# Two-layer trunk of gated attention mixers with hi/lo split matmuls

A Trainium2 kernel in Tile, and a series of changes to it. Each change is traced through the code, then its result is given.

The kernel records every step of a two-layer trunk as an `Op` with costs, tokens and buffers, and `Plan.run` then picks an order and an engine and emits the instructions. PE multiplies operands split into a high and a low part, ACT and DVE evacuate PSUM and split, POOL does small elementwise work, and SP issues nearly all the DMAs. In `attend`, each head's biased scores live as fp32 in the buffer `e`; "p hi" and "p lo" write the scaled weights back into `e` as fp16 pairs, and a transposing DMA carries them to `t16`. An op becomes ready only when the ops behind its tokens have been emitted, and buffers of one tag take slots in numbered order. Among ready ops the planned start time, then `key`, then `o.n` decide, and the order of emission fixes which access to overlapping bytes comes first.

## The inputs

The reference program's inputs, by name, type and shape:

~~~text
x: float32 [1, 256, 1024]
norm_gain: float32 [2, 1024]
w_in: float32 [2, 1024, 9808]
forget_bias: float32 [2, 8]
w_branch: float32 [2, 3, 512, 1024]
w_out: float32 [2, 1024, 1024]
final_gain: float32 [1024]
~~~

## The kernel

This version passes the check below. Parts that the changes do not touch are left out, as marked.

~~~python
from contextlib import ExitStack
import numpy as np
import concourse.bass as bass
import concourse.tile as tile
from concourse import mybir
from concourse._compat import with_exitstack
F32 = mybir.dt.float32
F32R = mybir.dt.float32r
F16 = mybir.dt.float16
AF = mybir.ActivationFunctionType
ALU = mybir.AluOpType
L = 2
S = 256
D = 1024
DIN = 9808
W = 512
KC = D // 128
EPS = 1e-6
MASKED = 1e30
FLOOR = -3.0e38
TAKEN = -3.3e38
COL = dict(qa=0, ka=512, va=1024, ga=1536, qb=2048, kb=2560, vb=3072, gb=3584,
           qc=4096, kc=4608, vc=5120, gc=5632, qi=6144, ki=6656, mg=6736)
NR = {"a": 0, "b": 1, "c": 2}
C_ID, C_UT, C_MASK, C_ROPE, C_TOK, C_FB, C_END = 0, 128, 256, 512, 1024, 1088, 1152
ATANH = (2.0, 0.666663146821, 0.400249102795, 0.279606027472, 0.281783350867)
SWAP = list(range(8, 16)) + list(range(0, 8)) + list(range(16, 32))
R_RING = 6
R_RAW = 4
MOVING = {"V": (192, 192), "C": (128, 0), "CK": (384, 384), "O": (128, 128)}
TAIL = {"ACT": 95.0, "DVE": 85.0, "POOL": 0.0, "PE": 0.0, "SP": 0.0}
STEP = 24.0
SPLIT_LEAD = 2.0
P_SCALE = 32768.0
T_ISSUE = 1400.0
T_LAND = 1600.0
AWAY = 500.0
SLACK = {"PE": 0.0, "ACT": 110.0, "DVE": 110.0, "SP": 1500.0}
MARGIN = 200.0
QK_MARGIN = 1000.0
WARM = 12
MTH = 8
NC1 = 4
LAND = 1200.0
X_AT = 4
X1_KEY = -94.7
NORM_KEY = (-50, -46)
W_KEY = (-50, 0.5)
PARTS = ((0, 1), (1, 2), (2, 4), (4, 8))
NB1 = 2
UNIT_ORDER = ((6, 1), (3, 1), (3, 2), (2, 1), (1, 2), (1, 1))
EARLY = 1.5
HT_KEY = (-50, 0.5)
BANKS = ("proj", "s", "t", "o")
def constants(forget_bias):
# ... lines 56 to 64 left out
    ct = np.ones((128, S), np.float32)
    st = np.zeros((128, S), np.float32)
    for b in (0, 64):
        ct[b:b + 8] = cos
        ct[b + 8:b + 16] = cos
        st[b:b + 8] = -sin
        st[b + 8:b + 16] = sin
    c[:, C_ROPE:C_ROPE + 256] = ct
    c[:, C_ROPE + 256:C_ROPE + 512] = st
    for t in range(2):
        cs, sn = cos[:, t * 128:(t + 1) * 128].T, sin[:, t * 128:(t + 1) * 128].T
        c[:, C_TOK + 16 * t:C_TOK + 16 * t + 16] = np.concatenate([cs, cs], 1)
        c[:, C_TOK + 32 + 16 * t:C_TOK + 48 + 16 * t] = np.concatenate([-sn, sn], 1)
    c[:, C_FB:C_FB + 8 * L] = forget_bias.reshape(1, 8 * L)
    return c
SHIFT = {}
CUR = [""]
PLAN_T = [0]
PREV = {}
class Tok:
    def __init__(self):
        self.w, self.r = [], []
class Buf(Tok):
    def __init__(self, tag):
        super().__init__()
        self.tag, self.left, self.slot, self.end = tag, 0, None, 0.0
        self.no, self.last = None, None
class Op:
    __slots__ = ("ways", "deps", "bufs", "new", "key", "n", "out", "need", "eng", "end", "lag", "name", "start",
                 "margin", "port", "half", "done", "quick")
class Plan:
    def __init__(self):
        self.ops, self.tags, self.made, self.taken = [], {}, {}, {}
    def tag(self, name, tiles):
        self.tags[name] = [[0.0, t] for t in tiles]
    def op(self, ways, reads, writes, key, lag=0.0, name="", touch=()):
        o = Op()
        o.ways, o.key, o.lag, o.name, o.margin, o.port, o.half, o.quick = ways, key, lag, name, 0.0, False, False, 0.0
        deps, o.bufs = {}, []
        for t in reads:
            for d in t.w:
                deps[id(d)] = d
        for t in writes:
            for d in t.w + t.r:
                deps[id(d)] = d
        for t in reads:
            t.r.append(o)
        for t in writes:
            t.w, t.r = [o], []
        for t in {id(t): t for t in list(reads) + list(writes) + list(touch)}.values():
            if isinstance(t, Buf):
                if t.no is None:
                    t.no = self.made[t.tag] = self.made.get(t.tag, -1) + 1
                t.left += 1
                o.bufs.append(t)
        o.deps = list(deps.values())
        o.n, o.out, o.need, o.end = len(self.ops), [], 0, None
        o.key += SHIFT.get(o.n, 0.0)
        for d in o.deps:
            if d is not o:
                d.out.append(o)
                o.need += 1
        self.ops.append(o)
        return o
    @staticmethod
    def seen(d, e):
        if d.eng == e == "PE":
            return d.end
        if d.eng == "SP":
            return d.done + d.lag
        return d.done + (1500.0 if e == "SP" else 200.0 if d.eng == "PE" else 79.0 if e == "POOL" else 33.0)
    def run(self, slack):
        free, last = {"SP": 1700.0}, {}
        port = {"DVE": 0.0, "POOL": 0.0}
        ready = [o for o in self.ops if o.need == 0]
        done = 0
        while ready:
            best = {}
            cand = []
            for o in ready:
                t = 0.0
                short = {}
                for b in o.bufs:
                    if b.slot is None:
                        short[b.tag] = short.get(b.tag, 0) + 1
                ok = all(b.slot is not None or b.no < self.taken.get(b.tag, 0) + short[b.tag] for b in o.bufs)
                for g, c in short.items() if ok else ():
                    f = self.tags[g]
                    if len(f) < c:
                        ok = False
                        break
                    t = max(t, sorted(x[0] for x in f)[c - 1])
                if not ok:
                    continue
                bw = None
                for w in o.ways:
                    e = w[0]
                    tt = max(t, free.get(e, 0.0))
                    if e in last and (o.half or last[e].half):
                        tt = max(tt, last[e].done + STEP)
                    for b in o.bufs:
                        if b.last is not None and b.last.eng != e:
                            tt = max(tt, self.seen(b.last, e))
                    for d in o.deps:
                        tt = max(tt, self.seen(d, e) + (0.0 if d.eng == e else o.margin) - o.quick)
                    if e == "POOL" or (e == "DVE" and o.port):
                        tt = max(tt, port["DVE" if e == "POOL" else "POOL"] - 138.0)
                    if bw is None or tt + w[1] + sum(w[3:]) < bw[0] + bw[1][1] + sum(bw[1][3:]):
                        bw = (tt, w)
                cand.append((bw[0], o.key, o.n, o, bw[1]))
                e = bw[1][0]
                if e not in best or bw[0] < best[e]:
                    best[e] = bw[0]
            if not cand:
                raise RuntimeError("plan is stuck: " + ", ".join(o.name for o in ready[:20]))
            e = min(best, key=best.get)
            lim = best[e] + slack.get(e, 0.0)
            t, _, _, o, w = min((c for c in cand if c[4][0] == e and c[0] <= lim), key=lambda c: (c[1], c[2]))
            ready.remove(o)
            for b in o.bufs:
                if b.slot is None:
                    f = self.tags[b.tag]
                    f.sort(key=lambda x: x[0])
                    b.slot = f.pop(0)
                    self.taken[b.tag] = self.taken.get(b.tag, 0) + 1
                    PREV.setdefault(o.n, []).extend(b.slot[2] if len(b.slot) > 2 else [])
            o.eng, o.start, o.end = e, t, t + w[1]
            o.done = o.end + TAIL[e]
            last[e] = o
            free[e] = o.end + (78.0 if e == "POOL" else 0.0)
            if e == "POOL" or (e == "DVE" and o.port):
                port[e] = o.done
            CUR[0] = f"{o.name}|{o.n}"
            w[2]()
            done += 1
            for b in o.bufs:
                if b.tag in BANKS:
                    b.last = o
                b.left -= 1
                b.end = max(b.end, self.seen(o, "SP" if b.tag == "raw" else "ACT"))
                b.users = getattr(b, "users", []) + [o.n]
                if b.left == 0:
                    self.tags[b.tag].append([b.end, b.slot[1], b.users])
            for q in o.out:
                q.need -= 1
                if q.need == 0:
                    ready.append(q)
        assert done == len(self.ops)
        return max(o.done for o in self.ops)
def t_act(n, ps):
    return (51.0 if ps else 94.0) + n / 1.2
def t_dve(n):
    return 68.0 + n / 0.96
def t_dve2(n):
    return 68.0 + n / 1.92
def t_pool(n):
    return 735.0
def t_mm(n):
    return (0.4414 if n < 512 else 0.4506) * n + 0.35
@with_exitstack
def hybrid_trunk(ctx, tc, x, w_in, w_branch, w_out, final_gain, consts, out):
    nc = tc.nc
    PE, ACT, DVE, POOL = nc.tensor, nc.scalar, nc.vector, nc.gpsimd
    pool = ctx.enter_context(tc.tile_pool(name="sb", bufs=1))
    psum = ctx.enter_context(tc.tile_pool(name="ps", bufs=1, space=bass.MemoryType.PSUM))
    ctx.enter_context(tc.manual_schedule())
    plan = Plan()
    def tag(name, n, shape, dt=F32):
        plan.tag(name, [pool.tile(shape, dt, name=f"{name}{i}") for i in range(n)])
    def ptag(name, n):
        plan.tag(name, [psum.tile([128, 512], F32, name=f"{name}{i}") for i in range(n)])
    def T(b):
        return b.slot[1]
    def pe(fn, cost, reads, writes, key, name="", margin=0.0, touch=()):
        o = plan.op([("PE", cost, fn)], reads, writes, key, 0.0, name, touch)
        o.margin = margin
        return o
    def act(fn, n, ps, reads, writes, key, name="", extra=0.0, touch=(), half=False):
        o = plan.op([("ACT", t_act(n, ps) + extra, fn)], reads, writes, key, 0.0, name, touch)
        o.half = half
    def dve(fn, n, reads, writes, key, name="", cost=None, touch=(), port=False, half=False):
        o = plan.op([("DVE", cost or t_dve(n), fn)], reads, writes, key, 0.0, name, touch)
        o.port, o.half = port, half
    def gps(fn, n, reads, writes, key, name="", cost=None):
        return plan.op([("POOL", cost or t_pool(n), fn)], reads, writes, key, 0.0, name)
    def dma(fn, nbytes, reads, writes, key, name="", lag=1900.0):
        return plan.op([("SP", nbytes / 330.0, fn)], reads, writes, key, lag, name)
    wh = [pool.tile([128, 1152], F32R, name=f"wh{i}") for i in range(R_RING)]
    fz = pool.tile([128, 6, 16], F32, name="fz")
    wl = [pool.tile([128, 1152], F32R, name=f"wl{i}") for i in range(R_RING)]
    ncs = pool.tile([128, 2, 8], F32, name="ncs")
    csum = pool.tile([128, 2, 8], F32, name="csum")
    V = [pool.tile([128, 2, 8, 128], F32R, name=f"v{i}") for i in range(2)]
    qs = [[pool.tile([128, S], F32R, name=f"q{p}{i}") for i in range(3)] for p in "hxy"]
    widx = pool.tile([128, 2, 8], F32, name="widx")
    hTh = pool.tile([128, KC, S], F32R, name="hTh")
    hTl = pool.tile([128, KC, S], F32R, name="hTl")
    og = [[pool.tile([128, 4, S], F32R, name=f"og{i}{p}") for p in "hl"] for i in range(2)]
    NBD = 3
    bd = [[pool.tile([128, 2, S], F32R, name=f"bd{i}{p}") for p in "hl"] for i in range(NBD)]
    pts = [pool.tile([128, 2, 768], F32R, name="pt")]
    cst = pool.tile([128, C_END], F32, name="cst")
    ident = cst[:, C_ID:C_ID + 128]
    ut = cst[:, C_UT:C_UT + 128]
    def causal(n):
        return cst[:, C_ROPE - n:C_ROPE]
    tok_t = [cst[:, C_TOK + 32 * i:C_TOK + 32 * i + 32].rearrange("p (t c) -> p t c", t=2) for i in range(2)]
    rope_t = (cst[:, C_ROPE:C_ROPE + 256], cst[:, C_ROPE + 256:C_ROPE + 512])
    ones = pool.tile([128, 128], F32, name="ones")
    xg = pool.tile([128, D + 128], F32, name="xg")
    gT = xg[:, D:D + L * KC].rearrange("p (l k) -> p l k", l=L)
    xs = [xg, pool.tile([128, D], F32, name="x1")]
    tmp6 = pool.tile([128, 1536], F32, name="tmp6")
    acc = pool.tile([128, KC, S], F32, name="acc")
    isc = pool.tile([128, 384], F32, name="isc")
    selb = pool.tile([128, 384], F32, name="selb")
    wf = pool.tile([128, S], F32, name="wf")
    cT = wf[:, :]
    half = pool.tile([128, 1], F32, name="half")
    small = pool.tile([128, 2, 4], F32, name="small")
    fsum = pool.tile([128, 2, 5], F32, name="fsum")
    kt = pool.tile([128, 2, 80], F32, name="kt")
# ... lines 287 to 290 left out
    k_selb = [Tok() for _ in range(2)]
    k_tmp = [Tok() for _ in range(2)]
    k_sq = [[Tok() for _ in range(5)] for _ in range(2)]
    k_x = [[Tok() for _ in range(2)] for _ in range(2)]
    k_ss = [[Tok() for _ in range(3)] for _ in range(2)]
    k_hT = [[[Tok() for _ in range(KC)] for _ in range(2)] for _ in range(2)]
    k_V = [[[Tok() for _ in range(2)] for _ in range(4)] for _ in range(2)]
    k_og = [[[Tok() for _ in range(4)] for _ in range(2)] for _ in range(2)]
    k_acc = [Tok() for _ in range(KC)]
    tag("raw", R_RAW, [128, 2048])
    plan.tag("wh", wh)
    plan.tag("wl", wl)
    plan.tag("qx", qs[1])
    plan.tag("qy", qs[2])
    plan.tag("qh", qs[0])
    plan.tag("pt", pts)
    plan.tag("bd", bd)
    for nm, n, cols, dt in (("rsh", 2, S, F32), ("rr", 3, S, F32),
                            ("th", 1, S, F32), ("g", 2, S, F32), ("e", 2, 960, F32), ("st", 6, 8, F32),
                            ("t16", 2, 768, F16), ("ot", 2, S, F32), ("t8", 3, 8, F32), ("mth", MTH, S, F32)):
        tag(nm, n, [128, cols], dt)
    kr = pool.tile([128, 2, 2, 16], F32, name="kr")
    ptag("proj", 3)
    ptag("s", 2)
    ptag("t", 2)
    ptag("o", 1)
    chunks, pieces = {}, {}
    def shifted(kind):
        at = MOVING[kind]
        return [slice((a - base) % 512 // 4, (a - base) % 512 // 4 + 1024) for a, base in zip(at, (128, 0))]
    def piece(key, ckey, ap, cshape, sel, shape, k, at=(slice(0, 1024), slice(0, 1024))):
# ... lines 322 to 326 left out
            def load():
                c.v = T(c)[:, :ca * cb].rearrange("p (a b) -> p a b", a=ca)
                nc.sync.dma_start(c.v, ap)
# ... lines 330 to 333 left out
        def hi():
            p[0].v = T(p[0])[:, at[0]][:, :a * b].rearrange("p (a b) -> p a b", a=a)
            ACT.activation(p[0].v, sel(c.v), AF.Copy)
        def lo():
            p[1].v = T(p[1])[:, at[1]][:, :a * b].rearrange("p (a b) -> p a b", a=a)
            DVE.tensor_tensor(p[1].v, sel(c.v), p[0].v.bitcast(F32), op=ALU.subtract)
        act(hi, a * b, False, [c], [p[0]], k - SPLIT_LEAD, f"hi {key}")
        dve(lo, a * b, [c, p[0]], [p[1]], k - SPLIT_LEAD, f"lo {key}", port=True)
        return p
    def win_b(l, c0, i, k):
        src = w_in[l][:, c0:c0 + 256].rearrange("(k p) c -> p k c", p=128)
        return piece(("B", l, c0, i), ("B", l, c0), src, [8, 256],
                     lambda r: r[:, :, i * 128:(i + 1) * 128], [8, 128], k)
    def rows_a(kind, w, l, c0, i, k):
        src = w[l][(i // 2) * 512:(i // 2 + 1) * 512, c0:c0 + 512].rearrange("(k p) c -> p k c", p=128)
        a = (i % 2) * 2
        return piece((kind, l, c0, i), (kind, l, c0, i // 2), src, [4, 512], lambda r: r[:, a:a + 2, :], [2, 512], k,
                     shifted("O" if kind == "O" else "V"))
    def wbr(l, n, j, k):
        src = w_branch[l][n][:, (j // 2) * 256:(j // 2 + 1) * 256].rearrange("(k p) c -> p k c", p=128)
        return piece(("Y", l, n, j // 2), ("Y", l, n, j // 2), src, [4, 256], lambda r: r, [4, 256], k)
    def split_to(hi, lo, src, n, ps, reads, wh, wl, key, scale=None, name=""):
        if scale is None:
            act(lambda: ACT.activation(hi(), src(), AF.Copy), n, ps, reads, [wh], key, name)
            dve(lambda: DVE.tensor_tensor(lo(), src(), hi().bitcast(F32), op=ALU.subtract), n,
                reads + [wh], [wl], key, name, port=not ps)
        else:
            act(lambda: ACT.activation(hi(), src(), AF.Copy, scale=scale), n, ps, reads, [wh], key, name)
            dve(lambda: DVE.scalar_tensor_tensor(lo(), src(), scale, hi().bitcast(F32), op0=ALU.mult,
                                                 op1=ALU.subtract), n, reads + [wh], [wl], key, name, port=not ps)
    def mm_ops(o, terms, cost, writes, key, name, first, last):
        n = len(terms)
        def emit():
            for i, (a, b, _) in enumerate(terms):
                PE.matmul(o(), a(), b(), start=first and i == 0, stop=last and i == n - 1)
        reads = list({id(r): r for t in terms for r in t[2]}.values())
        pe(emit, cost * n, reads, writes, key, name)
    units = [0]
    def unit(name):
        units[0] += 1
        return units[0] - 1
# ... lines 375 to 415 left out
    def new_bd():
        b = Buf("bd")
        return b, [[Tok(), Tok(), Tok()] for _ in range(2)]
    HD = D // 2
# ... lines 420 to 434 left out
    def rstd(t, key, early):
        if not early:
            dve(lambda: DVE.scalar_tensor_tensor(small[:, t, 2:3], small[:, t, 0:1], EPS, small[:, t, 1:2], op0=ALU.add,
                                                 op1=ALU.add), 1, [k_ss[t][0], k_ss[t][1]], [k_ss[t][2]], key, "mean", 90.0)
        gps(lambda: POOL.tensor_tensor(small[:, t, 3:4], small[:, t, 2:3], half, op=ALU.pow), 0, [], [k_ss[t][2]],
            key, "rstd", 560.0)
# ... lines 441 to 450 left out
    def norm_to_hT(l, t, key, keys=None):
        early = l == t == 0
        for i in range(2):
            sum_sq(t, i, key, early, l == 0)
        rstd(t, key, early)
        parts = []
        if early:
            for a, b in PARTS:
                k_p, n = Tok(), (b - a) * 128
                parts += (b - a) * [k_p]
                o, src, r = tmp6[:, a * 128:b * 128], xs[t][:, a * 128:b * 128], small[:, t, 3:4]
                plan.op([("ACT", t_act(n, False) + 93.0, lambda o=o, src=src, r=r: ACT.activation(o, src, AF.Copy, scale=r)),
                         ("DVE", t_dve2(n) + 61.0, lambda o=o, src=src, r=r: DVE.tensor_scalar(o, src, r, None, op0=ALU.mult))],
                        [k_tmp[a // 4], k_x[t][a // 4], k_ss[t][2]], [k_p], keys[0] - 0.3 + keys[1] * a, 0.0, "norm")
        else:
            for i in range(2):
                scaled(i, xs[t][:, i * HD:(i + 1) * HD], t, [k_x[t][i]], key)
        step = 1 if early else 2
        for b in range(KC // step):
            if keys:
                key = keys[0] + keys[1] * b * step
            ps = Buf("ts"[b % 2])
            def tr(b=b, ps=ps):
                for k in range(step):
                    c = b * step + k
                    PE.transpose(T(ps)[:, k * 128:(k + 1) * 128], tmp6[:, c * 128:(c + 1) * 128], ident)
            pe(tr, 110.0 * step, [k_tmp[b * step // 4], k_id] + parts[b:b + 1], [ps], key, "hT")
            for k in range(step):
                c = b * step + k
                sl = (slice(None), c, slice(t * 128, (t + 1) * 128))
                src = lambda ps=ps, k=k: T(ps)[:, k * 128:(k + 1) * 128]
                g = gT[:, l, c:c + 1]
                act(lambda sl=sl, src=src, g=g: ACT.activation(hTh[sl], src(), AF.Copy, scale=g), 128, True,
                    [ps, k_gT], [k_hT[0][t][c]], key, "hT", 93.0)
            for k in range(step):
                c = b * step + k
                sl = (slice(None), c, slice(t * 128, (t + 1) * 128))
                src = lambda ps=ps, k=k: T(ps)[:, k * 128:(k + 1) * 128]
                g = gT[:, l, c:c + 1]
                dve(lambda sl=sl, src=src, g=g: DVE.scalar_tensor_tensor(
                    hTl[sl], src(), g, hTh[sl].bitcast(F32), op0=ALU.mult, op1=ALU.subtract), 128,
                    [ps, k_gT, k_hT[0][t][c]], [k_hT[1][t][c]], key, "hT", t_dve(128) + 61.0)
    def final_part(t, c, n, i, key, on_dve):
        a = acc.rearrange("p k c -> p (k c)")
        x, sq = xs[t][:, c:c + n], a[:, D + c:D + c + n]
# ... lines 496 to 506 left out
    def final_mean(t, key):
        s = lambda i: fsum[:, t, i:i + 1]
        dve(lambda: DVE.scalar_tensor_tensor(s(3), s(0), EPS, s(1), op0=ALU.add, op1=ALU.add), 1, k_sq[t][:2], [k_sq[t][3]],
            key, "mean", 90.0)
        return s(3)
    def final_norm(t, out_rows, key, parts):
# ... lines 513 to 521 left out
        A, B, C = slice(0, c), slice(c, e), slice(e, D)
# ... lines 523 to 535 left out
    def gate_rows(heads, writes, key):
        def load():
            for hd in heads:
                j = hd % 6
                nc.sync.dma_start(tmp6[:, j * S:(j + 1) * S], cT[hd::8, :].unsqueeze(1).to_broadcast([16, 8, S]))
        dma(load, 512 * S * len(heads), [k_cT], writes, key, "rows")
    def write_q(src, n_ps, key, scale=None, name="q"):
# ... lines 543 to 553 left out
        return q, kx
    def scores(q, k, ktoks, key, margin=MARGIN, shared=False):
        s0, s1 = Buf("s"), Buf("s")
        kt = [t for h in ktoks for t in h]
        q, kx = q
        def go():
            qh, x = T(q[0]), [T(q[1]), T(q[2])]
            kh, kl = T(k)
            for o, sl, n in ((T(s0)[:, :256], slice(0, 128), 128), (T(s1), slice(128, 256), 256)):
                PE.matmul(o.rearrange("p (h c) -> p h c", h=2), qh[:, sl], kl[:, :, :n], start=True, stop=False)
                for h in range(2):
                    PE.matmul(o[:, h * n:(h + 1) * n], x[h][:, sl], kh[:, 0 if shared else h, :n], start=False, stop=h == 1)
        pe(go, 811.0, [q[0], q[1], q[2], k] + kx + kt, [s0, s1], key, "qk", margin)
        return s0, s1
    class Pair:
        def __init__(self, mixer, p, vi, oi):
            self.mixer, self.p, self.vi, self.oi = mixer, p, vi, oi
        def ev_q(self, ps, key):
            key -= EARLY
            if self.mixer == "c":
                self.q = write_q((lambda: T(ps)[:, :S], ps), True, key, -0.125)
            else:
                r = rope(ps, key)
                self.q = write_q((lambda: T(r), r), False, key, -0.125)
        def ev_k(self, ps, key):
            self.k, self.kt = new_bd()
            src = ps if self.mixer == "c" else rope(ps, key - EARLY)
            write_bd(src, self.k, self.kt, key - EARLY, self.mixer == "c")
            self.attend(key + 1)
        def ev_g(self, ps, key):
# ... lines 584 to 591 left out
        def bias(self, h, key, e, ex):
# ... lines 593 to 602 left out
            for t, (a, n) in enumerate(((0, 128), (128, 256))):
                dve(lambda t=t, a=a, n=n: DVE.scalar_tensor_tensor(
                    ex(a, n), row[:, :n], ncs[:, t, hd:hd + 1], causal(n), op0=ALU.add, op1=ALU.add),
                    n, [k_row[j], k_tmp[0], k_tmp[1], k_cs, k_cst], [kb[t]], key, "fb", t_dve(n) + 61.0, touch=[e], port=True)
            return ex, kb
        def attend(self, key):
            e = Buf("e")
            ex = lambda h, a, n: T(e)[:, 192 + 384 * h + a:192 + 384 * h + a + n]
            bs = [self.bias(h, key, e, lambda a, n, h=h: ex(h, a, n)) for h in range(2)]
            s0, s1 = scores(self.q, self.k, self.kt, key, QK_MARGIN if self.mixer == "a" and self.p < 3 else MARGIN)
            pt = Buf("pt")
            w16 = lambda: T(e).bitcast(F16)
            kp = [[Tok(), Tok()] for _ in range(2)]
            gone = []
            for h in range(2):
                b, bt = bs[h]
                st = Buf("st")
                kt, k_hi, k_lo, k_r = [Tok(), Tok()], [Tok(), Tok()], [Tok(), Tok()], Tok()
                parts = ((0, 0, 128, s0), (1, 128, 256, s1))
                hi = lambda a, n, h=h: w16()[:, 768 * h + a:768 * h + a + n]
                lo = lambda a, n, h=h: w16()[:, 768 * h + 384 + a:768 * h + 384 + a + n]
                for t, a, n, s in parts:
                    dve(lambda t=t, a=a, n=n, s=s, st=st, b=b, h=h: DVE.tensor_tensor_reduce(
                        ex(h, a, n), T(s)[:, h * n:(h + 1) * n], b(a, n), 1.0, 3e38, ALU.add, ALU.min,
                        T(st)[:, t:t + 1]), n, [s, bt[t]], [kt[t]], key, "max", touch=[e, st])
                for t, a, n, s in parts:
                    act(lambda t=t, a=a, n=n, st=st, h=h: ACT.activation(
                        ex(h, a, n), ex(h, a, n), AF.Exp, bias=T(st)[:, t:t + 1], scale=-1.0,
                        accum_out=T(st)[:, 2 + t:3 + t]), n, False, [], [kt[t]], key, "exp", 185.0, touch=[e, st])
                dve(lambda st=st: DVE.reciprocal(T(st)[:, 4:6], T(st)[:, 2:4]), 1, kt, [k_r], key, "recip", 75.0, touch=[st])
                dve(lambda st=st: DVE.tensor_scalar(T(st)[:, 4:6], T(st)[:, 4:6], P_SCALE, None, op0=ALU.mult), 1, [], [k_r],
                    key, "recip", 75.0, touch=[st])
                for t, a, n, s in parts:
                    def on_act(t=t, a=a, n=n, st=st, h=h, hi=hi):
                        ACT.activation(hi(a, n), ex(h, a, n), AF.Copy, scale=T(st)[:, 4 + t:5 + t])
                    def on_dve(t=t, a=a, n=n, st=st, h=h, hi=hi):
                        DVE.tensor_scalar(hi(a, n), ex(h, a, n), T(st)[:, 4 + t:5 + t], None, op0=ALU.mult)
                    plan.op([("ACT", t_act(n, False) + 93.0, on_act), ("DVE", 129.0 + 0.52 * n, on_dve, AWAY)], [kt[t], k_r] + gone,
                            [k_hi[t]], key, 0.0, "p hi", touch=[e, st]).port = True
                for t, a, n, s in parts:
                    dve(lambda t=t, a=a, n=n, st=st, h=h, hi=hi, lo=lo: DVE.scalar_tensor_tensor(
                        lo(a, n), ex(h, a, n), T(st)[:, 4 + t:5 + t], hi(a, n), op0=ALU.mult, op1=ALU.subtract), n,
                        [k_hi[t], k_r] + k_lo[:t], [kt[t], k_lo[t]], key, "p lo", t_dve(n) + 61.0, touch=[e, st], port=True)
                gone = k_lo
                k_t = [Tok(), Tok()]
                t16 = Buf("t16")
                def tr(h=h, t16=t16):
                    nc.sync.dma_start_transpose(T(t16).rearrange("p (a b) -> p a b", a=6), w16()[:, 768 * h:768 * h + 768])
                plan.op([("SP", T_ISSUE, tr)], k_hi + k_lo, k_t, key, T_LAND, "pT", touch=[e, t16]).quick = 1400.0
                for i in range(2):
                    to = lambda h=h, i=i: T(pt)[:, h, 384 * i:384 * i + 384]
                    src = lambda t16=t16, i=i: T(t16)[:, 384 * i:384 * i + 384]
                    plan.op([("ACT", t_act(384, False), lambda to=to, src=src: ACT.activation(to(), src(), AF.Copy)),
                             ("DVE", t_dve2(384), lambda to=to, src=src: DVE.tensor_copy(to(), src()), AWAY)],
                            [k_t[i]], [kp[h][i]], key, 0.0, "pT", touch=[pt, t16]).port = True
            o = Buf("o")
            v = V[self.vi]
            def av():
                a, b = slice(0, 256), slice(256, 384)
                a2, b2 = slice(384, 640), slice(640, 768)
                for h in range(2):
                    hd = 2 * self.p + h
                    ov = T(o)[:, h * S:(h + 1) * S]
                    PE.matmul(ov, v[:, 0, hd], T(pt)[:, h, a], start=h == 0, stop=False)
                    PE.matmul(ov[:, 128:], v[:, 1, hd], T(pt)[:, h, b], start=False, stop=h == 1)
                    PE.matmul(ov[:64, 128:], v[:, 1, hd, :64], T(pt)[:, h, b2], start=False, stop=False, skip_group_check=h == 1)
                    PE.matmul(ov[:64], v[:, 0, hd, :64], T(pt)[:, h, a2], start=False, stop=h == 1, skip_group_check=h == 1)
            kv = [t for p in k_V[self.vi] for t in p]
            pe(av, 700.0, kv + [pt] + [t for h in kp for t in h], [o], key, "av", MARGIN)
# ... lines 672 to 674 left out
        def gated(self):
            o, g, key = self.o, self.g, self.o_key
            t = Buf("ot")
            kt = [Tok(), Tok()]
            for h in range(2):
                r = slice(64 * h, 64 * h + 64)
                act(lambda r=r, h=h: ACT.activation(T(t)[r], T(o)[64:, h * S:(h + 1) * S], AF.Copy), S, True,
                    [o], [kt[h]], key, "og", touch=[t], half=True)
                dve(lambda r=r, h=h: DVE.tensor_tensor(T(t)[r], T(o)[:64, h * S:(h + 1) * S], T(t)[r], op=ALU.add),
                    S, [o], [kt[h]], key, "og", touch=[t], half=True)
            plan.op([("POOL", t_pool(S), lambda: POOL.tensor_tensor(T(t), T(t), T(g), op=ALU.mult)),
                     ("DVE", t_dve(S), lambda: DVE.tensor_tensor(T(t), T(t), T(g), op=ALU.mult))],
                    [g] + kt, [t], key, 0.0, "og").port = True
            gh, gl = og[self.oi]
            split_to(lambda: gh[:, self.p], lambda: gl[:, self.p], lambda: T(t), S, False, [t],
                     k_og[self.oi][0][self.p], k_og[self.oi][1][self.p], key, 0.5 / P_SCALE, "og")
    def write_bd(src, b, toks, key, ps, shared=False):
# ... lines 692 to 695 left out
        else:
            act(lambda: ACT.activation(T(b)[0][up, 0], T(src)[up, :S], AF.Copy), S, ps, [src], [toks[0][0]], key, "bd", touch=[b],
                half=True)
        for h, o in enumerate((up, dn)):
            g, x = (0, up) if shared else (h, o)
            s = lambda x=x: T(src)[x, :S]
            hi = lambda x=x, g=g: T(b)[0][x, g]
            lo = lambda o=o, h=h: T(b)[1][o, h]
            if not (shared and h):
                y = dn if x is up else up
                act(lambda hi=hi, y=y, g=g: ACT.activation(T(b)[0][y, g], hi().bitcast(F32), AF.Copy), S, False, [toks[g][0]],
                    [toks[g][1]], key, "bd", touch=[b], half=True)
            dve(lambda hi=hi, lo=lo, s=s: DVE.tensor_tensor(lo(), s(), hi().bitcast(F32), op=ALU.subtract), S,
                [src, k_bdz, toks[g][0]], [toks[h][2]], key, "bd", touch=[b], port=not ps, half=True)
    def index_keys(key):
        rot, (ct, st), (ra, rb) = kt[:, :, :16], tok_t, (kr[:, 0], kr[:, 1])
        for f, w in ((lambda: DVE.tensor_tensor(rb[:, :, :8], kt[:, :, 8:16], st[:, :, :8], op=ALU.mult), k_kr),
                     (lambda: DVE.tensor_tensor(rb[:, :, 8:], kt[:, :, :8], st[:, :, 8:], op=ALU.mult), k_kr),
                     (lambda: DVE.tensor_tensor(ra, rot, ct, op=ALU.mult), k_kr)):
            dve(f, 0, k_kt + [k_rope], [w], key, "krope", 100.0, port=True)
        dve(lambda: DVE.tensor_tensor(rot, ra, rb, op=ALU.add), 0, [k_kr], k_kt, key, "krope", 100.0, port=True)
        ps = Buf("t")
        def tr():
            for t in range(2):
                PE.transpose(T(ps)[:64, t * 128:(t + 1) * 128], kt[:, t, :64], ident)
        pe(tr, 130.0, k_kt + [k_id], [ps], key, "kT", MARGIN)
        b, toks = new_bd()
        write_bd(ps, b, toks, key, True, shared=True)
        return b, toks
    def forget(l, key):
        sc = float(np.float32(8 ** -0.5 * 64 ** -0.5))
        dve(lambda: DVE.tensor_scalar(widx, kt[:, :, 64:72], sc, None, op0=ALU.mult), 16, k_kt, [k_widx], key, "wf")
        z, na, e, u, c, lf = [fz[:, i].rearrange("p (t c) -> p t c", t=2) for i in range(6)]
        fb = cst[:, C_FB + 8 * l:C_FB + 8 * l + 8].unsqueeze(1).to_broadcast([128, 2, 8])
        def pre():
            DVE.tensor_tensor(z, kt[:, :, 72:80], fb, op=ALU.add)
            DVE.scalar_tensor_tensor(na, z, -1.0, z, op0=ALU.mult, op1=ALU.min)
        dve(pre, 0, k_kt + [k_rope], [k_lf], key, "lf", 300.0)
# ... lines 734 to 747 left out
        def cum():
            PE.matmul(T(cs)[:, :16], ut, lf.rearrange("p t c -> p (t c)"), start=True, stop=False)
            PE.matmul(T(cs)[:, 8:16], ones, lf[:, 0], start=False, stop=True)
# ... lines 751 to 757 left out
        def tr2():
            for t in range(2):
                PE.transpose(T(pt)[:, t * 128:(t + 1) * 128], wf[:, t * 128:(t + 1) * 128], ident)
# ... lines 761 to 814 left out
    def merged(j):
        v = V[j // 4].rearrange("p t h c -> p (t h c)")
        i = j % 4
        return [v[:, (2 * i + p) * S:(2 * i + p + 1) * S] for p in range(2)]
# ... lines 819 to 855 left out
    def block(i):
        a, n = 128 * (i * HD + (i > 1) * L * KC), HD + (i == 1) * L * KC
        return x[a:a + 128 * n].rearrange("(p c) -> p c", p=128)
    orr = out.rearrange("b (t p) d -> (b t) p d", p=128)
    def load(dst, src, n, writes, key, name, lag=1900.0):
        dma(lambda: nc.sync.dma_start(dst, src), n, [], writes, key, name, lag)
    for a, b, w in ((0, HD, [k_x[0][0]]), (HD, D + L * KC, [k_x[0][1], k_gT])):
        load(xs[0][:, a:b], block(a // HD), 512 * (b - a), w, -102 + a / HD, "x0", LAND)
    def identity():
        POOL.memset(ident, 0.0)
        POOL.affine_select(out=ident, in_=ident, compare_op=ALU.not_equal, fill=1.0, base=0, pattern=[[-1, 128]],
                           channel_multiplier=1)
    gps(identity, 0, [], [k_id], -98, "ident", 900.0)
    def late_loads():
        for i in range(2):
            load(xs[1][:, i * HD:(i + 1) * HD], block(X_AT + i), 512 * HD, [k_x[1][i]], X1_KEY + 0.01 * i, "x1", LAND)
        load(cst[:, C_ROPE:], consts[:, C_ROPE:], 512 * 640, [k_rope], -12 + 1.5, "rope")
        load(cst[:, C_UT:C_ROPE], consts[:, C_UT:C_ROPE], 512 * 384, [k_cst], -12 + 2.5, "cst")
# ... lines 874 to 885 left out
    def v_units(l, m, vi):
        gets = [lambda k, i=i: rows_a("A", w_in, l, COL["v" + m], i, k) for i in range(4)]
        for t in range(2):
            ra = [lambda k, p=p, t=t: [k_hT[p][t][k]] for p in range(2)]
            u, ps = unit_a(f"v{m}{t}", gets, t, hA[0], hA[1], ra)
            v_out(ps, t, vi, [ps], u)
    def v_out(ps, t, vi, deps, key, h0=0, nh=8):
        hi, lo = V[vi][:, t, h0:h0 + nh, :64], V[vi][:, t, h0:h0 + nh, 64:]
        n = nh * 64
        src = lambda: T(ps)[:, :n].rearrange("p (h c) -> p h c", h=nh)
        kv = [k for i in (2 * t, 2 * t + 1) for k in k_V[vi][i]]
        act(lambda: ACT.activation(hi, src(), AF.Copy), n, True, deps, kv, key, "v", touch=[ps])
        dve(lambda: DVE.tensor_tensor(lo, src(), hi.bitcast(F32), op=ALU.subtract), n, deps, kv, key, "v", touch=[ps])
# ... lines 899 to 923 left out
                    def emit(t=t, w=w, h=h, i=i, v=v, n=n):
                        left[t] -= 1
                        PE.matmul(T(ps[t]), h(i, t), v(w, n), start=left[t] == 23, stop=left[t] == 0)
# ... lines 927 to 931 left out
    def va_units(l, vi):
# ... lines 933 to 951 left out
        for side, (w, slots) in enumerate(((256, ((0, 4), (4, 8))), (336, ((0, 3), (3, 6), (6, 8))))):
# ... lines 953 to 977 left out
                            def emit(t=t, wi=wi, hi=hi, js=js, p=p, n=n, a=a, w=w, ps=ps, left=left):
                                for x in js:
                                    left[t] -= 1
                                    PE.matmul(T(ps[t])[:, :w], hA[hi](a + x, t), T(p[wi])[:, ats[w > 256][wi]][:, :n * w].rearrange(
                                        "p (k c) -> p k c", k=n)[:, x], start=left[t] == 23, stop=left[t] == 0)
# ... lines 983 to 986 left out
            for t in range(2):
                v_out(ps[t], t, vi, done[t], u[t], 4 * side, 4)
                if side:
                    act(lambda t=t, ps=ps: ACT.activation(kt[:, t], T(ps[t])[:, 256:336], AF.Copy), 80, True, done[t], [k_kt[t]],
                        u[t], "kt", touch=[ps[t]])
        return us[3]
    def pair_unit(l, m, pr, kind, p):
        c0 = COL[kind + m] + (p // 2) * 256
        u, ps = unit_b(f"{kind}{m}{p}", lambda k: win_b(l, c0, p % 2, k))
        getattr(pr, "ev_" + kind)(ps, u)
    def mixer(l, m, vi, oi):
        prs = [Pair(m, p, vi, oi) for p in range(4)]
        return [lambda kind=kind, p=p: pair_unit(l, m, prs[p], kind, p)
                for hf in range(2) for kind in ("qkg" if hf else "qgk") for p in (2 * hf, 2 * hf + 1)]
    def m_of(l, n, gates, js):
        return [lambda j=j: unit_m(l, n, j, gates) for j in js]
    def y_of(l, n, oi, rank, gates, js):
        return [lambda j=j: unit_y(l, n, j, oi, gates, rank) for j in js]
    def between(main, fill, first=0):
        main = [main[i:i + 2] for i in range(0, len(main), 2)]
        fill = [fill[i:i + 2] for i in range(0, len(fill), 2)]
        r, n = [], len(main) - first
        for i, f in enumerate(main):
            r += f
            if i >= first:
                for g in fill[(i - first) * len(fill) // n:(i - first + 1) * len(fill) // n]:
                    r += g
        return r
    def alternate(a, b):
        r = []
        for i in range(0, max(len(a), len(b)), 2):
            r += a[i:i + 2] + b[i:i + 2]
        return r
# ... lines 1020 to 1022 left out
    for l in range(L):
# ... lines 1024 to 1031 left out
        def index_unit(p):
            u, ps = unit_b(f"qi{p}", lambda k: win_b(l, COL["qi"] + (p // 2) * 256, p % 2, k))
            index_scores(p, ps, kb, ktoks, u)
            if p == 3:
                select(u + 3, 2.0)
# ... lines 1037 to 1053 left out
        for hh in range(2):
            gets = [lambda k, i=i: rows_a("O", w_out, l, hh * 512, i, k) for i in range(4)]
            for t in range(2):
                ra = [lambda k, p=p: [k_mg[k][p]] for p in range(2)]
                cols = [(0, 256), (256, 256)] if last and hh + t == 2 else [(0, 512)]
                for i, (c, n) in enumerate(cols):
                    u, ps = unit_a(f"o{hh}{t}", gets, t, mA[0], mA[1], ra, c, n)
                    c += hh * 512
                    o = xs[t][:, c:c + n]
                    dve(lambda o=o, ps=ps, n=n: DVE.tensor_tensor(o, o, T(ps)[:, :n], op=ALU.add), n, [ps], [k_x[t][hh]],
                        u - 4, "res")
                    if last:
                        final_part(t, c, n, hh + i, u - 4, i == 1)
                if last and hh == 1:
                    final_norm(t, orr[t], u - 4, 1 + len(cols))
                elif hh == 1:
                    norm_to_hT(l + 1, t, u - 2)
    PLAN_T.append(plan)
    PLAN_T[0] = plan.run(SLACK)
_INS = ['x', 'norm_gain', 'w_in', 'forget_bias', 'w_branch', 'w_out', 'final_gain']
_OUTS = [((1, 256, 1024), 'float32')]
def kernel(**inputs):
    import concourse.bacc as _bacc
    from concourse.bass_utils import run_bass_kernel_spmd as _run
    nc = _bacc.Bacc("TRN2", target_bir_lowering=False, num_devices=1, dynamic_dma_scratch_size=1024)
    arrays, args = {}, []
    feed = {n: np.ascontiguousarray(inputs[n]) for n in _INS}
    rows, gains = feed["x"].reshape(2, 128, D), feed.pop("norm_gain").reshape(L * KC, 128).T
    first = [feed["w_in"][0][128 * i:128 * i + 128, COL["va"]:COL["va"] + 512] for i in range(KC)]
    blocks = [rows[0][:, :D // 2], np.concatenate([rows[0][:, D // 2:], gains], 1)] + first
    blocks[X_AT:X_AT] = [rows[1][:, :D // 2], rows[1][:, D // 2:]]
    feed["x"] = np.concatenate([b.ravel() for b in blocks])
    feed["consts"] = constants(feed.pop("forget_bias"))
    for name, a in feed.items():
        arrays[f"in_{name}_dram"] = a
        args.append(nc.dram_tensor(f"in_{name}_dram", a.shape, mybir.dt.from_np(a.dtype), kind="ExternalInput").ap())
    for i, (shape, dtype) in enumerate(_OUTS):
        dt = mybir.dt.from_np(np.dtype(dtype))
        args.append(nc.dram_tensor(f"out_{i}_dram", shape, dt, kind="ExternalOutput").ap())
    with tile.TileContext(nc) as tc:
        hybrid_trunk(tc, *args)
    r = _run(nc, [arrays], core_ids=[0])
    return r.results[0]["out_0_dram"]
~~~

## The check

Each version is built for the chip and then run in the instruction-level simulator with its race detector on. The run must end, and the outputs must be finite and agree with the reference within bounds. A version can fail by a data race (a PSUM bank conflict among them), a semaphore race, a deadlock, NaN or inf, wrong values, a read of memory that it has not written, or a refusal by the build. The simulator fills memory that was never written with NaN and refuses most reads of bytes that still belong to an earlier tile. Tile gives a tile its slot at its first write; tiles of one tag take their slots in the order in which the code first writes them, while other ready work may be reordered; a deadlock over slots is found when the kernel is built.

## Change 1, to the kernel above

~~~diff
--- before.py
+++ after.py
@@ -642,7 +642,7 @@
                 for t, a, n, s in parts:
                     dve(lambda t=t, a=a, n=n, st=st, h=h, hi=hi, lo=lo: DVE.scalar_tensor_tensor(
                         lo(a, n), ex(h, a, n), T(st)[:, 4 + t:5 + t], hi(a, n), op0=ALU.mult, op1=ALU.subtract), n,
-                        [k_hi[t], k_r] + k_lo[:t], [kt[t], k_lo[t]], key, "p lo", t_dve(n) + 61.0, touch=[e, st], port=True)
+                        [k_hi[t], k_r], [kt[t], k_lo[t]], key, "p lo", t_dve(n) + 61.0, touch=[e, st], port=True)
                 gone = k_lo
                 k_t = [Tok(), Tok()]
                 t16 = Buf("t16")
~~~

The second "p lo" operation of each head no longer lists the first one's token, `k_lo[:t]`, among its reads. Two things are to be checked: whether the "p lo" of part 0 is always emitted before that of part 1 writes `lo(128, 256)` over bytes of `ex(h, 0, 128)`, and whether the "p hi" of part 0 has read those bytes by then.

Both "p lo" ops of a head run on DVE with one `key`. Part 1's now depends on the writers of `k_hi[1]` and `k_r` and on the users of `kt[1]`; part 0's "p lo" is none of them. Let ACT come free 200 ns after an idle DVE. "p hi" of part 0 ends on ACT at 200 + 294 = 494, against 196 + `AWAY` = 696, so ACT takes it. Part 1's would end there at 894, against 262 + 500 = 762, so DVE takes it. With `TAIL` and 33 ns, DVE sees part 1's `hi` at 380 and part 0's at 622. The gap exceeds the slack of 110, and "p lo" of part 1 is emitted first.

In words of `e`, `ex(0, 0, 128)` is 192–319 and `lo(128, 256)` is 256–383. Part 0's "p hi" was emitted before, but its "p lo" has still to read 256–319, now fp16 pairs. A weight above one half leaves a residual of up to 8. A residual of 4 in a word's upper half reads as fp32 512; times 32768 over a sum of at most 128, less `hi`, it passes fp16's 65504. `lo(0, 128)` becomes inf, and the transposing DMA reads it.

Verdict: it produces NaN or inf.

Result: the version produced NaN or inf.

~~~text
NonfiniteError: e1_129 has 1 nonfinite elements, 0.0010172526041666665%
~~~

## Change 2, to the kernel above

~~~diff
--- before.py
+++ after.py
@@ -99,7 +99,7 @@
         self.tags[name] = [[0.0, t] for t in tiles]
     def op(self, ways, reads, writes, key, lag=0.0, name="", touch=()):
         o = Op()
-        o.ways, o.key, o.lag, o.name, o.margin, o.port, o.half, o.quick = ways, key, lag, name, 0.0, False, False, 0.0
+        o.ways, o.key, o.lag, o.name, o.margin, o.port, o.half = ways, key, lag, name, 0.0, False, False
         deps, o.bufs = {}, []
         for t in reads:
             for d in t.w:
@@ -166,10 +166,10 @@
                         if b.last is not None and b.last.eng != e:
                             tt = max(tt, self.seen(b.last, e))
                     for d in o.deps:
-                        tt = max(tt, self.seen(d, e) + (0.0 if d.eng == e else o.margin) - o.quick)
+                        tt = max(tt, self.seen(d, e) + (0.0 if d.eng == e else o.margin))
                     if e == "POOL" or (e == "DVE" and o.port):
                         tt = max(tt, port["DVE" if e == "POOL" else "POOL"] - 138.0)
-                    if bw is None or tt + w[1] + sum(w[3:]) < bw[0] + bw[1][1] + sum(bw[1][3:]):
+                    if bw is None or tt + w[1] < bw[0] + bw[1][1]:
                         bw = (tt, w)
                 cand.append((bw[0], o.key, o.n, o, bw[1]))
                 e = bw[1][0]
~~~

The planner no longer initialises `o.quick`, no longer subtracts it from dependency times, and no longer adds `w[3:]` when it picks an engine. Two things are to be checked: whether no remaining code reads `quick` on an operation that never had it set, and whether the order and engines that `run` now chooses still keep every overlap inside `e` covered by declared tokens.

`__slots__` still lists `"quick"`, and `.quick = 1400.0` on the transposing "pT" op only stores into that slot. The read of it stood in the `tt = max(...)` line over `o.deps`, which now ends with `o.margin))`. The DVE ways of "p hi" and "pT" keep `AWAY` as a fourth element, while `run` works with `w[0]`, `w[1]` and `w[2]`. Nothing unset is read.

`run` takes ops from `ready`, where `need` is 0, so a token edge holds for every start time and engine. In words of `e`, head 0 has `ex` at 192–319 and 320–575, `lo` at 192–255 and 256–383, and head 1's `hi` lies at 384–575. Part 0's `lo` trails the reads of its own source. Part 1's covers 256–319 of part 0's source; `k_lo[:t]` puts it behind part 0's "p lo", which waits for `k_hi[0]`, and its words 320–383 trail its own reads. Head 1's "p hi" waits for `gone`, both `k_lo` tokens of head 0. The DMA waits for `k_hi + k_lo`. Each overlap has its edge.

Verdict: it passes the check.

Result: the version passed the check.

## Change 3, to the kernel above

This one passes the check and is taken as given; later changes start from it.

~~~diff
--- before.py
+++ after.py
@@ -32,8 +32,8 @@
 STEP = 24.0
 SPLIT_LEAD = 2.0
 P_SCALE = 32768.0
-T_ISSUE = 1400.0
-T_LAND = 1600.0
+T_ISSUE = 1250.0
+T_LAND = 1500.0
 AWAY = 500.0
 SLACK = {"PE": 0.0, "ACT": 110.0, "DVE": 110.0, "SP": 1500.0}
 MARGIN = 200.0
@@ -77,7 +77,52 @@
         c[:, C_TOK + 32 + 16 * t:C_TOK + 48 + 16 * t] = np.concatenate([-sn, sn], 1)
     c[:, C_FB:C_FB + 8 * L] = forget_bias.reshape(1, 8 * L)
     return c
-SHIFT = {}
+SHIFT = {
+    0: -12, 1: -7.5, 3: -12, 4: -11.5, 25: 4.5, 28: 1, 35: -1, 38: -7.5, 45: -4, 46: -11.5, 47: -4, 71: -12,
+    89: -11.5, 97: -12, 98: -12, 99: 1, 116: -11.5, 117: -9, 188: 3.5, 228: 2, 253: 0.5, 259: -12, 263: 6, 270: 6,
+    273: -2.5, 274: -5.5, 283: 1, 286: -9, 300: 6, 304: -3, 308: -12, 310: -12, 330: 6, 342: 6, 352: 4.5, 353: 6,
+    355: -12, 356: -6.5, 357: -11, 358: -12, 364: 6, 374: 4, 379: 2, 380: 3.5, 387: -12, 390: -7.5, 395: -12,
+    441: 4.5, 445: 6, 448: -0.5, 449: -5.5, 450: -11.5, 451: -3.5, 452: -4, 455: 4, 456: -5, 457: -8, 458: -12,
+    459: -6.5, 463: 6, 464: -12, 485: 3, 488: 2, 490: -5.5, 491: -12, 495: -10.5, 498: -12, 504: -12, 509: 4.5,
+    518: -12, 520: -4.5, 528: -12, 529: -12, 534: 6, 535: -6, 537: -10.5, 545: -0.5, 548: -2, 553: -8, 568: 3.5,
+    571: -11, 573: -11, 574: 1.5, 581: 4.5, 602: -6.5, 607: -5.5, 610: 2.5, 615: -12, 620: -12, 621: -8, 622: -7,
+    623: -12, 624: -10, 626: 1.5, 632: -11.5, 640: 6, 642: -11, 643: -12, 663: -11, 664: 4, 669: -12, 679: -2,
+    692: -12, 697: 4, 698: -1.5, 702: -12, 707: 4, 712: -12, 718: -12, 727: -7.5, 729: 3.5, 743: -1, 750: -2, 774: -4,
+    797: -12, 821: -4.5, 827: -12, 841: 0.5, 857: 2.5, 859: 2.5, 862: -12, 892: -2, 893: -8, 906: -12, 982: -12,
+    985: -5, 987: 3.5, 999: 4.5, 1002: 3.5, 1005: -6, 1006: -0.5, 1010: 2.5, 1014: -2.5, 1015: -4, 1017: -12,
+    1026: -9, 1030: -12, 1051: 1.5, 1063: -11, 1066: 6, 1070: -8, 1093: -12, 1113: -8.5, 1116: -8, 1209: -9.5,
+    1210: -8.5, 1211: -5, 1216: -2, 1223: -2, 1225: -6, 1226: -12, 1238: -7, 1245: -3.5, 1255: -1, 1257: -2,
+    1259: -12, 1260: -12, 1288: 6, 1292: -12, 1296: -12, 1307: -12, 1318: 2, 1322: -6, 1323: -12, 1337: -12,
+    1345: -12, 1362: -10.5, 1364: -10.5, 1369: 4.5, 1371: -10.5, 1372: -11.5, 1373: -10, 1381: -12, 1384: -5,
+    1385: -2.5, 1386: 0.5, 1391: -6, 1392: -11, 1394: -11.5, 1395: -12, 1400: -9, 1409: 6, 1410: -12, 1417: -0.5,
+    1418: -12, 1419: -7, 1421: -4, 1425: -5.5, 1440: -8, 1443: -10, 1458: 5, 1471: -12, 1484: -7, 1485: -3, 1487: 3.5,
+    1489: -3, 1494: 6, 1497: -7.5, 1528: -12, 1649: 0.5, 1712: 4.5, 1716: 5, 1720: -7, 1748: 6, 1749: 3.5, 1756: 3.5,
+    1757: 4.5, 1768: -10, 1799: 6, 1802: -4.5, 1805: -6, 1821: -6.5, 1844: -4.5, 1861: 1.5, 1866: -8.5, 1882: -4,
+    1887: -5.5, 1895: 6, 1923: -6, 1927: 5.5, 1967: 5, 1980: 4.5, 1982: 2.5, 2000: -7, 2040: -11, 2041: -7, 2042: -12,
+    2045: -10, 2047: -6, 2048: -6, 2051: -8, 2057: -10, 2058: -12, 2060: -10.5, 2073: 5.5, 2074: -12, 2084: -12,
+    2087: -10, 2088: -4.5, 2090: -12, 2091: -12, 2094: -12, 2103: -3.5, 2104: -11, 2105: -12, 2106: -11, 2107: -12,
+    2108: -10.5, 2115: 0.5, 2118: -12, 2131: -5, 2137: -11, 2139: -12, 2148: -6, 2159: 2.5, 2167: -12, 2169: -7,
+    2181: -12, 2182: 4.5, 2183: -12, 2184: -7.5, 2185: -12, 2188: -12, 2193: -9, 2203: -3.5, 2207: 2.5, 2211: -8,
+    2213: -8, 2224: 6, 2227: -12, 2230: -11, 2231: -2.5, 2241: -4, 2249: -11, 2259: -9.5, 2274: -5.5, 2275: -12,
+    2276: -6, 2277: -12, 2278: -11, 2279: 4.5, 2285: -2, 2289: -12, 2310: -11.5, 2320: -1, 2328: 5, 2338: -11.5,
+    2339: -10, 2340: -12, 2344: 6, 2348: -12, 2360: -4, 2363: -5, 2383: -10.5, 2421: 4.5, 2453: -12, 2454: 4.5,
+    2455: -1.5, 2458: -12, 2460: -12, 2465: -8, 2467: -9.5, 2469: -12, 2493: 4.5, 2515: -12, 2516: -12, 2517: 6,
+    2528: -9.5, 2553: -9, 2579: -12, 2585: -10, 2587: -11.5, 2588: -3, 2589: -7.5, 2598: -12, 2631: -12, 2651: -11.5,
+    2652: -11, 2656: -3, 2780: -6, 2789: -1.5, 2790: -12, 2791: -12, 2798: -9.5, 2800: -9, 2802: -12, 2822: -12,
+    2824: -12, 2827: -11, 2835: -12, 2836: -3.5, 2837: -9, 2846: -6, 2849: -12, 2851: -12, 2879: -8, 2884: -7,
+    2885: -12, 2896: -5, 2899: -12, 2900: -5, 2908: -11, 2921: -12, 2924: -11, 2926: -8, 2929: -7.5, 2934: -7.5,
+    2954: -6.5, 2962: -12, 2968: -3, 2970: -1.5, 2972: -7.5, 2973: -2, 2980: -7.5, 2985: -5, 2991: -10, 2992: -2,
+    3005: -1.5, 3009: -8, 3018: -10.5, 3032: -8, 3044: -12, 3046: -12, 3047: -5, 3048: -3, 3049: -2.5, 3050: -12,
+    3073: 2, 3076: -12, 3100: -7.5, 3103: -2,
+}
+WAY = {
+    46: 1500, 99: 1500, 485: 1500, 490: -1500, 498: 1500, 509: 1500, 534: -1500, 535: 1500, 548: -1500, 553: -1500,
+    632: -1500, 679: -1500, 692: -1500, 857: -1500, 862: -1500, 1001: 1500, 1010: 1500, 1014: -1500, 1015: -1500,
+    1216: -1500, 1283: -1500, 1290: 1500, 1373: -1500, 1391: -1500, 1392: -1500, 1417: -1500, 1421: 1500, 1443: 1500,
+    1485: 1500, 1489: 1500, 2047: 1500, 2051: -1500, 2114: -1500, 2115: -1500, 2193: -1500, 2207: -1500, 2211: -1500,
+    2212: -1500, 2241: -1500, 2249: -1500, 2285: 1500, 2458: 1500, 2802: -1500, 2846: -1500, 3005: 1500, 3103: 1500,
+    3124: 1500,
+}
 CUR = [""]
 PLAN_T = [0]
 PREV = {}
@@ -252,10 +297,11 @@
     wh = [pool.tile([128, 1152], F32R, name=f"wh{i}") for i in range(R_RING)]
     fz = pool.tile([128, 6, 16], F32, name="fz")
     wl = [pool.tile([128, 1152], F32R, name=f"wl{i}") for i in range(R_RING)]
+    qs = {p: [pool.tile([128, S], F32R, name=f"q{p}{i}") for i in range(3)] for p in "xy"}
     ncs = pool.tile([128, 2, 8], F32, name="ncs")
     csum = pool.tile([128, 2, 8], F32, name="csum")
     V = [pool.tile([128, 2, 8, 128], F32R, name=f"v{i}") for i in range(2)]
-    qs = [[pool.tile([128, S], F32R, name=f"q{p}{i}") for i in range(3)] for p in "hxy"]
+    qs.update({p: [pool.tile([128, S], F32R, name=f"q{p}{i}") for i in range(3)] for p in "h"})
     widx = pool.tile([128, 2, 8], F32, name="widx")
     hTh = pool.tile([128, KC, S], F32R, name="hTh")
     hTl = pool.tile([128, KC, S], F32R, name="hTl")
@@ -300,9 +346,9 @@
     tag("raw", R_RAW, [128, 2048])
     plan.tag("wh", wh)
     plan.tag("wl", wl)
-    plan.tag("qx", qs[1])
-    plan.tag("qy", qs[2])
-    plan.tag("qh", qs[0])
+    plan.tag("qx", qs["x"])
+    plan.tag("qy", qs["y"])
+    plan.tag("qh", qs["h"])
     plan.tag("pt", pts)
     plan.tag("bd", bd)
     for nm, n, cols, dt in (("rsh", 2, S, F32), ("rr", 3, S, F32),
~~~

## Change 4, on top of change 3

~~~diff
--- before.py
+++ after.py
@@ -32,8 +32,8 @@
 STEP = 24.0
 SPLIT_LEAD = 2.0
 P_SCALE = 32768.0
-T_ISSUE = 1250.0
-T_LAND = 1500.0
+T_ISSUE = 1400.0
+T_LAND = 1600.0
 AWAY = 500.0
 SLACK = {"PE": 0.0, "ACT": 110.0, "DVE": 110.0, "SP": 1500.0}
 MARGIN = 200.0
@@ -165,6 +165,8 @@
         o.deps = list(deps.values())
         o.n, o.out, o.need, o.end = len(self.ops), [], 0, None
         o.key += SHIFT.get(o.n, 0.0)
+        if len(ways) > 1 and o.n in WAY:
+            o.ways = [w + (WAY[o.n],) if w[0] == "DVE" else w for w in ways]
         for d in o.deps:
             if d is not o:
                 d.out.append(o)
~~~

`T_ISSUE` and `T_LAND` return to 1400 and 1600, and operations listed in `WAY` get that number appended to their DVE way as a choice penalty. Two things are to be checked: whether `run` handles the lengthened way tuples, negative penalties included, as choice weights only, and whether each operation is correct on whichever engine it lands, with its tokens ordering it there.

The new line touches ops with `len(ways) > 1` and only the tuple whose `w[0]` is `"DVE"`. A "p hi" way with an entry of -1500 becomes "DVE", cost, function, 500, -1500, and `sum(w[3:])` is -1000. That sum stands on both sides of the `bw` comparison and nowhere else: the start is `tt`, built from `free`, `seen` and other planned times, the end is `t + w[1]`, and the call is `w[2]()`. A negative number can change the engine and cannot pull an op before its dependencies.

"norm", "p hi" and "pT" offer ACT or DVE: a Copy with a scale column against `tensor_scalar` with the same column, or a plain copy. "og" offers POOL or DVE for one multiply of `T(t)` and `T(g)`. Both are tiles of the SBUF pool, so the rule on the PSUM page of the Trainium skill that GpSimd cannot touch PSUM is kept. `o.deps` names ops, and `need` counts them before an engine is known. "p lo" follows "p hi" by `k_hi[t]` on either engine and subtracts the `hi` that was stored.

Verdict: it passes the check.

Result: the version passed the check.
